# A change to a kernel

A Trainium2 kernel in Tile for eight cores. Each change is traced through the code before it is run; then its result is given, and at the end why.

## The inputs

From the reference program:

~~~python
D_MODEL = 1024
BATCH = 1
SEQ = 1024
DEPTH = 1
DEC_BATCH = 1
DEC_SEQ = 256
PAST_LEN = 128
N_META = 16
ATTN_WIDTH = 512
HYENA_WIDTH = D_MODEL - ATTN_WIDTH
N_HEADS = 4
QK_NOPE = 128
QK_ROPE = 64
V_HEAD = ATTN_WIDTH // N_HEADS
Q_LORA = 256
KV_LORA = 128
ROPE_BASE = 10000.0
Q_BLOCK = 128
HYENA_ORDER = 2
SHORT_CONV = 3
FILTER_EMB = 33
FILTER_BANDS = (FILTER_EMB - 1) // 2
FILTER_HIDDEN = 64
N_FILTERS = HYENA_ORDER * 2 * HYENA_WIDTH
DECAY_TARGET = 1e-2
FAST_DECAY_PCT = 0.3
SLOW_DECAY_PCT = 1.5
D_FF = 4 * D_MODEL
NORM_EPS = 1e-6
IN_COLS = Q_LORA + KV_LORA + QK_ROPE + (HYENA_ORDER + 1) * HYENA_WIDTH
kernel_name = "hymba_mla_hyena_encoder"
~~~

The reference program's inputs, by name, type and shape, before any split over the cores:

~~~text
x_prompt: bfloat16 [1, 1024, 1024]
x_sample: bfloat16 [1, 256, 1024]
meta_tokens: bfloat16 [16, 1024]
pre_mix_g: bfloat16 [1, 1024]
w_in: bfloat16 [1, 1024, 1984]
q_norm_g: bfloat16 [1, 256]
w_uq: bfloat16 [1, 256, 768]
kv_norm_g: bfloat16 [1, 128]
w_ukv: bfloat16 [1, 128, 1024]
conv_w: bfloat16 [1, 3, 1536]
f_w1: bfloat16 [1, 33, 64]
f_b1: bfloat16 [1, 64]
f_freq: bfloat16 [1, 64]
f_w2: bfloat16 [1, 64, 64]
f_b2: bfloat16 [1, 64]
f_w3: bfloat16 [1, 64, 2048]
f_decay: bfloat16 [1, 2048]
hy_bias: bfloat16 [1, 2, 512]
attn_out_g: bfloat16 [1, 512]
hy_out_g: bfloat16 [1, 512]
w_o: bfloat16 [1, 1024, 1024]
post_mix_g: bfloat16 [1, 1024]
pre_mlp_g: bfloat16 [1, 1024]
w_ff1: bfloat16 [1, 1024, 4096]
w_ff2: bfloat16 [1, 4096, 1024]
post_mlp_g: bfloat16 [1, 1024]
~~~

## The kernel

This version passes the check below. Parts that the changes do not touch are left out, as marked.

~~~python
import numpy as np
from concourse import mybir
import concourse.bass as bass
from concourse.replica_groups import get_cc_xor_peer_info
F32, BF, F16 = mybir.dt.float32, mybir.dt.bfloat16, mybir.dt.float16
ACT = mybir.ActivationFunctionType
OP = mybir.AluOpType
AX = mybir.AxisListType
GROUP = [list(range(8))]
EPS = 1e-6
LP, LS = 1040, 272
TP, NTP, TS, NTS = 106, 5, 72, 2
WP, WS = TP * NTP, TS * NTS
# ... lines 14 to 158 left out
    for nm, (n, a, b) in sorted(SIZES.items(), key=lambda kv: (-(kv[1][2] - kv[1][1] >= 6), -kv[1][0])):
        if nm in INSIDE:
# ... lines 161 to 168 left out
    for nm, (host, o) in INSIDE.items():
# ... lines 170 to 174 left out
def _dft(L, T, nt, rows):
    W, H = T * nt, L // 2
# ... lines 177 to 199 left out
def _tables():
# ... lines 201 to 204 left out
    tv = np.zeros((128, 21), np.float32)
    for L, T, nt, o in ((LP, TP, NTP, 0), (LS, TS, NTS, 5)):
# ... lines 207 to 215 left out
    mats = np.concatenate([eye, -eye, fold, dup], 1).astype(np.float16)
    inv = 1.0 / (10000.0 ** (np.arange(0, 64, 2) / 64.0))
    rope = np.zeros((8, 128, 176), np.float32)
    for r in range(8):
        pos = np.concatenate([16 + 128 * r + np.arange(128), 16 + 32 * r + np.arange(32), np.arange(16)])
        ang = pos[None, :] * inv[:, None]
        c, s = np.cos(ang), np.sin(ang)
        rope[r] = np.concatenate([c, c, -s, s], 0)
# ... lines 224 to 229 stand in the diff
    d_dp = nc.inline_tensor(_dft(LP, TP, NTP, 112), name="dft_p")
    d_ds = nc.inline_tensor(np.ascontiguousarray(_dft(LS, TS, NTS, 80).transpose(1, 0, 2, 3)), name="dft_s")
    d_feats = nc.inline_tensor(feats_np, name="feats_c")
    d_tv = nc.inline_tensor(tv_np, name="tv_c")
# ... lines 234 to 240 stand in the diff
    es = ExitStack()
    with es:
        es.enter_context(nc.allow_non_contiguous_dma(reason="strips"))
        es.enter_context(nc.allow_low_precision(reason="16-bit operands"))
        es.enter_context(tc.manual_schedule(engines={mybir.EngineType.PE, mybir.EngineType.Activation, mybir.EngineType.DVE, mybir.EngineType.Pool, mybir.EngineType.SP}))
        cst = es.enter_context(tc.sbuf_pool(name="cst", bufs=1))
        rot = es.enter_context(tc.sbuf_pool(name="rot", bufs=2))
        rot_ln = es.enter_context(tc.sbuf_pool(name="rotln", bufs=2))
        rl = es.enter_context(tc.sbuf_pool(name="rl", bufs=3))
        ps1 = es.enter_context(tc.psum_pool(name="ps1", bufs=4))
        ps2 = es.enter_context(tc.psum_pool(name="ps2", bufs=2))
# ... lines 252 to 254 left out
        def TL(shape, dt, name, first=True):
            if name in made:
                return made[name]
            n = (2 if dt != F32 else 4) * int(np.prod(shape[1:]))
            assert n <= SIZES[name][0], (name, n)
# ... lines 260 to 268 stand in the diff
            tc.add_manual_dep(inst.ins, other.ins.name, SYNC_DEP, reason="load order")
        def bulk(out, in_, gate=None):
            i_ = sync.dma_start(out=out, in_=in_)
            if len(chain) >= 3:
                after(i_, chain[-3])
            if gate is not None:
                after(i_, gate)
            chain.append(i_)
            return i_
        mats = cst.tile([128, 512], F16, name="mats")
        I16, NI16, FM, DUP = (mats[:, 128 * i:128 * (i + 1)] for i in range(4))
        ones = cst.tile([128, 512], BF, name="ones")
# ... lines 281 to 283 left out
        xo1 = TL([128, 1024], BF, name="xo1")
        xo2 = TL([48, 1024], BF, name="xo2")
        vecF = TL([3, 128], BF, name="vecF")
        vecA = TL([8, 128], BF, name="vecA")
        vecK = TL([3, 128], BF, name="vecK")
        vecB = TL([11, 128], BF, name="vecB")
        vecC = TL([32, 128], BF, name="vecC")
        tv = TL([128, 21], F32, name="tv")
        ft = TL([33, 2, WP + WS], F16, name="ft")
        fw1 = TL([33, 64], BF, name="fw1")
        fw2 = TL([128, 128], BF, name="fw2")
        fw3 = TL([128, 4, 64], BF, name="fw3")
        dcr = TL([1, 4, 64], BF, name="dcr")
        wc = TL([128, 8, 512], BF, name="wc")
        rope = TL([128, 176], F32, name="rope")
        wu = TL([128, 8, 3, 64], BF, name="wu")
        vrow = {}
        def rows(q, tile_, base, lst):
            rowi = 0
            for nm, n in lst:
                q.dma_start(out=tile_[rowi:rowi + n, :], in_=ins[nm][0].rearrange("(k p) -> k p", p=128))
                vrow[nm] = base + rowi
                rowi += n
        sync.dma_start(out=xo1[:], in_=ins["x_prompt"][0, :, :])
        act.dma_start(out=mats[:], in_=d_mats[:, :])
        rows(act, vecA, 0, (("pre_mix_g", 8),))
# ... lines 310 to 347 stand in the diff
            b_ = bank()
            mm(b_[:, 0:n], src[:, :], I16[0:n, 0:n])
            dve.tensor_copy(dst, b_[:, 0:n])
        def V(nm, i=0, n=1):
            return vt[:, vrow[nm] + i:vrow[nm] + i + n]
        def warm(n):
            b_ = bank()
            for _ in range(n):
                mm(b_[:, :], ones[:, 0:128], ones[:, :])
        def colnorm(dst, sq_parts, n, dim):
            b_ = bank()
            for i, sp in enumerate(sq_parts):
                mm(b_[:, 0:n], ones[:, 0:128], sp, start=i == 0, stop=i == len(sq_parts) - 1)
            ms = rot_ln.tile([128, 176], F32, name="lg")
            act.activation(ms[:, 0:n], b_[:, 0:n], ACT.Ln, scale=1.0 / dim, bias=epsT[:, 0:1])
            act.activation(dst, ms[:, 0:n], ACT.Exp, scale=-0.5)
        def rstd(dst, src, P, dim):
            ms = rot.tile([128, 1], F32, name="ms")
            act.activation(ms[0:P, :], src, ACT.Ln, scale=1.0 / dim, bias=epsT[0:P, 0:1])
            act.activation(dst, ms[0:P, :], ACT.Exp, scale=-0.5)
        def adv(gen, n=1):
            for _ in range(n):
                if next(gen, gen) is gen:
# ... lines 371 to 383 stand in the diff
                    nd = need.get(id(g_))
# ... lines 385 to 402 stand in the diff
                    continue
                if out[0] == "need":
                    need[id(g_)] = out[1]
                    continue
# ... lines 407 to 427 stand in the diff
        kva = TL([128, 8, 2, 160], F16, name="kva")
        for lo, hi in ((0, 2), (1042, 1046), (1318, 1320)):
            dve.memset(aT[:, :, lo:hi], 0.0)
        CF = WP + WS
        MAGIC = 12582912.0
# ... lines 433 to 441 stand in the diff
            act.activation(junk[0:P, :], xt[0:P, :], ACT.Square, accum_out=ss[0:P, :])
            rs = rot.tile([128, 1], F32, name="rs")
            rstd(rs[0:P, :], ss[0:P, :], P, 1024)
            return rs
        def xscale(xt, P, c0, rs):
            dg = rot.tile([128, 128], F16, name="dg")
            dve.tensor_scalar(dg[0:P, 0:P], I16[0:P, 0:P], rs[0:P, :], None, OP.mult)
            for kk in range(2):
# ... lines 450 to 497 stand in the diff
                mm(ck[:, m * 176:(m + 1) * 176], wc[:, k, 256 + m * 128:384 + m * 128], aown[:, k, :], start=k == 0, stop=k == 7)
        pieces = []
        for lo in (0, 337):
            b = bank()
            mm(b[:, 0:337], fw2[:, :], hid1[:, lo:lo + 337])
# ... lines 503 to 558 stand in the diff
            for hf in (0, 4):
                bulk(w1[k][:, hf:hf + 4, :], ins["w_ff1"][0, hf * 128:(hf + 4) * 128, 512 * k:512 * (k + 1)].rearrange("(k p) c -> p k c", p=128), gate=gate)
        xA, xB = TL([128, 512], BF, name="xA"), TL([128, 512], BF, name="xB")
        xS = TL([128, 256], BF, name="xS")
        gmP, glP = TL([128, 512], BF, name="gmP"), TL([128, 512], BF, name="glP")
        gmS, glS = TL([128, 256], BF, name="gmS"), TL([128, 256], BF, name="glS")
        def late_rows():
# ... lines 566 to 570 left out
            for j in range(4):
                for tl, nm in ((gmS, "post_mix_g"), (glS, "post_mlp_g")):
                    sync.dma_start(out=tl[32 * j:32 * (j + 1), :], in_=ins[nm][:, 256 * j:256 * (j + 1)].to_broadcast([32, 256]))
                sync.dma_start(out=xS[32 * j:32 * (j + 1), :], in_=ins["x_sample"][0, :, 256 * j:256 * (j + 1)])
        KP = TL([128, 2, 2, WP], F32, name="KP")
        KS = TL([128, 2, 2, WS], F32, name="KS")
        cbs = {}
# ... lines 578 to 590 stand in the diff
                eng.memset(tq[0:1, 0, 0, o_, 1, :], 0.0)
            sd = TL([T, 2, 2, nt, 2, 64], F16, name="sd%d" % L)
            cb = TL([T, 4, nt, 2, 64], F16, name="cb%d" % L)
            for ab in range(2):
                f_, g_ = tq[:, ab, :, :, 0, :], tq[:, ab, :, :, 1, :]
                eng.tensor_tensor(sd[:, 0, ab], f_, g_, OP.add)
                eng.tensor_tensor(sd[:, 1, ab], f_, g_, OP.subtract)
            fl = lambda a: a.rearrange("p i o c -> p (i o c)")
            for ty in range(2):
                eng.tensor_tensor(fl(cb[:, 2 * ty]), fl(sd[:, ty, 0]), fl(sd[:, ty, 1]), OP.add if ty == 0 else OP.subtract)
                eng.tensor_tensor(fl(cb[:, 2 * ty + 1]), fl(sd[:, ty, 0]), fl(sd[:, ty, 1]), OP.subtract if ty == 0 else OP.add)
            cbs[L] = cb
            yield 0.0, (("dve", 3.0),) if nt > 2 else (("pool", 4.0),), key
        def get(nch):
            return dbl()[:] if nch == 2 else bank()[:].unsqueeze(1)
        def spectra(o_, T, nt, W, D, K, L):
            yield "need", "cb%d" % L
            cb = cbs[L]
            nch = 2 if W > 512 else 1
            cw_ = W // nch
            for ri in range(2):
                t = get(nch)
                for c in range(nch):
                    for i in range(nt):
                        mm(t[0:64, c, 0:cw_], cb[:, 2 * ri, i, o_, :], D[0:T, ri, i, c * cw_:(c + 1) * cw_], start=i == 0, stop=i == nt - 1)
                        mm(t[64:128, c, 0:cw_], cb[:, 2 * ri + 1, i, o_, :], D[0:T, 2 + ri, i, c * cw_:(c + 1) * cw_], start=i == 0, stop=i == nt - 1)
                act.mul(K[:, o_, ri, :].rearrange("p (c w) -> p c w", c=nch), t[:, 0:nch, 0:cw_], 1.0 / L)
                pool.tensor_scalar(K[0:64, o_, ri, 0:1], K[0:64, o_, ri, 0:1], 0.5, None, OP.mult)
                busy("act", 0.65 if nch == 2 else 0.35)
                yield 0.27 * nt if nch == 2 else 0.15, (), ("K%s%d" % ("p" if nch == 2 else "s", o_) if ri else None)
        qa = TL([128, 4, 160], F16, name="qa")
        qr = TL([128, 4, 160], F16, name="qr")
        def queries():
# ... lines 624 to 662 left out
        Z = TL([128, 3, CU], F16, name="Z")
        pool.memset(Z[:, :, 0:1], 0.0)
        pool.memset(Z[:, :, CU - 1:CU], 0.0)
        def uproj(g):
            t = dbl()
            for c in range(2):
                w_ = 266
                for k in range(8):
                    a0 = 1 + c * w_
                    mm(t[0:64, c, 0:w_], wu[:, k, g, :], aT[:, k, a0:a0 + w_], start=k == 0, stop=k == 7)
                    b0 = 1043 - c * w_
                    mm(t[64:128, c, 0:w_], wu[:, k, g, :], aT[:, k, b0:b0 - w_:-1], start=k == 0, stop=k == 7)
            act.copy(U[:, g, 0:532].rearrange("p (c w) -> p c w", c=2), t[:, :, 0:266])
            yield 2.2, (("act", 0.7),)
            b = bank()
            for k in range(8):
                mm(b[0:64, 0:146], wu[:, k, g, :], aT[:, k, SB_:SB_ + 146], start=k == 0, stop=k == 7)
                b0 = SB_ + 274
# ... lines 681 to 686 stand in the diff
                    mm(t[:, c, 0:265], dgc[:, 3 * j + g, :], U[:, g, 265 * c + j:265 * c + j + 265], start=j == 0, stop=j == 2)
            dve.tensor_copy(Z[:, g, 1:1 + WP].rearrange("p (c w) -> p c w", c=2), t[:, :, 0:265])
            pool.memset(Z[64:128, g, 1:2], 0.0)
            yield 0.85, (("dve", 0.7),), "zp%d" % g
            b = bank()
            for j in range(3):
                mm(b[:, 0:WS], dgc[:, 3 * j + g, :], U[:, g, SOFF + j:SOFF + j + WS], start=j == 0, stop=j == 2)
            dve.tensor_copy(Z[:, g, SOFF + 1:SOFF + 1 + WS], b[:, 0:WS])
            pool.memset(Z[64:128, g, SOFF + 1:SOFF + 2], 0.0)
            yield 0.25, (("dve", 0.3),), "zs%d" % g
        def hyena(T, nt, W, D, K, base, sfx):
# ... lines 698 to 702 left out
            for o_ in range(2):
                gate = Z[:, o_, base:base + W]
# ... lines 705 to 740 left out
                for c in range(nch):
                    sl = slice(c * cw_, (c + 1) * cw_)
                    for i in range(nt):
                        st, sp = i == 0, i == nt - 1
                        mm(t[0:64, c, 0:cw_], YT[:, 0, i, 0:64], D[0:T, 0, i, sl], start=st, stop=False)
                        mm(t[64:128, c, 0:cw_], YT[:, 0, i, 64:128], D[0:T, 4, i, sl], start=st, stop=False)
                    for i in range(nt):
                        st, sp = i == 0, i == nt - 1
# ... lines 749 to 767 left out
            P, L = (128, LP) if nch == 2 else (32, LS)
            hsd = hsds[sfx]
            b = bank()
            for S in range(8):
                t0 = 16 + P * S
                c0 = t0 if S < 4 else W - 1 - L + t0
# ... lines 774 to 781 left out
        def attention():
# ... lines 783 to 791 left out
            sm = TL([128, 5, 8], F32, name="sm")
# ... lines 793 to 798 left out
            def keys(j0):
                b = bank()
                for j in range(j0, min(10, j0 + 4)):
                    src = kva[:, j, 0, 0:128] if j < 8 else kss[:, (j - 8) * 128:(j - 7) * 128]
                    mm(b[:, (j - j0) * 128:(j - j0 + 1) * 128], src, I16)
                n = min(10, j0 + 4) - j0
                (act.copy if j0 != 4 else dve.tensor_copy)(kvK[:, j0:j0 + n, :].rearrange("p j c -> p (j c)"), b[:, 0:n * 128])
# ... lines 806 to 812 stand in the diff
                    b = bank()
                    mm(b[:], qa[:, h, 0:128], kva[:, 4 * c:4 * c + 4, 0, 0:128], start=True, stop=False)
                    mm(b[:], qr[:, h, 0:128], kva[:, 4 * c:4 * c + 4, 1, 0:128], start=False, stop=True)
                    dve.tensor_reduce(sm[:, h, c:c + 1], b[:], AX.X, OP.max)
                    sc_[h].append(b)
                dve.tensor_scalar(sm[:, h, 0:1], sm[:, h, 0:1], sm[:, h, 1:2], mxm[:, h:h + 1], OP.max, OP.max)
                dve.tensor_scalar(sm[:, h, 1:2], sm[:, h, 0:1], -SCL, None, OP.mult)
                Pt = TL([128, 1040], F16, name="Pt%d" % (h % 2))
                for c in range(2):
# ... lines 822 to 833 stand in the diff
                        mm(b[:, j * 128:(j + 1) * 128], Pt[:, (4 * c + j) * 128:(4 * c + j + 1) * 128], dg[:])
                    (act.copy if c else dve.tensor_copy)(PT[:, 4 * c:4 * c + 4, h, :], b[:].rearrange("p (j q) -> p j q", j=4))
                b = bank()
                mm(b[0:16, 0:128], Pt[:, 1024:1040], dg[:])
                dve.tensor_copy(PTm[:, h, :], b[0:16, 0:128])
            def head(h):
                yield "need", ("att" if h < 2 else "tr%d" % (h - 2))
# ... lines 841 to 851 stand in the diff
            keys(4)
            yield 0.25, (("dve", 0.6),)
            keys(8)
            yield 0.25, (("act", 0.7),)
# ... lines 856 to 877 left out
            dg = rot.tile([128, 128], F16, name="dga")
# ... lines 879 to 909 left out
                dve.scalar_tensor_tensor(mx[:, h, :], oS[:, h, :], V("attn_out_g", h), ro[:], OP.mult, OP.mult)
            yield 0.4, (("act", 0.6), ("dve", 1.2)), "mx"
        def mixhalf():
            yield "need", "mx"
            for nm, P, c0, n in GR:
                mixb[nm] = bank()
                for k in range(4):
                    for j in range(128 // P):
                        mm(mixb[nm][P * j:P * (j + 1), 0:n], mx[:, k, c0:c0 + P], wo[:, k, j * n:(j + 1) * n], start=k == 0, stop=False)
                yield 1.0, ()
        GR = (("A", 64, 0, 512), ("B", 64, 64, 512), ("S", 32, 128, 256))
# ... lines 921 to 929 stand in the diff
                yield "need", key
            load_w1(0)
            load_w1(1)
            late_rows()
            for k in (2, 3, 4):
                load_w1(k)
            yield 0.0, ()
# ... lines 937 to 945 stand in the diff
        def hys():
            yield from hyena(TS, NTS, WS, dsm, KS, SOFF + 1, "s")
            yield "need", "hsdp"
            send("s")
            yield 0.0, ()
        def then(*gens):
            for g_ in gens:
                yield from g_
        def guarded(key, gen):
            yield "need", key
            yield from gen
        def at(t, gen):
            yield "at", t
# ... lines 959 to 981 stand in the diff
            st = rot.tile([128, 2], F32, name="hst")
            hq = act.activation(junk[0:P], hrcs[sfx][:], ACT.Square, accum_out=st[0:P, 0:1])
            hst.append(st)
        for k in (5, 6, 7):
# ... lines 986 to 990 left out
        for (P, c0, hrc), st in zip(((128, 0, hrcs["p"]), (32, 128, hrcs["s"])), hst):
            rstd(st[0:P, 1:2], st[0:P, 0:1], P, 512)
            dg = rot.tile([128, 128], F16, name="hdg")
# ... lines 994 to 1017 left out
        for nm, P, c0, n in GR:
            proj(lambda k: wo[:, k, :], mx, range(4, 8), P, c0, n, mixb[nm], 0, 7)
        for nm, P, c0, n in GR:
            ssq[nm] = square(mixb[nm][:, 0:n], n)
            yg[nm] = TL([128, n], F32, name="yg" + nm)
            dve.tensor_tensor(yg[nm][:], mixb[nm][:, 0:n], (gmS if nm == "S" else gmP)[:], OP.mult)
        for nm, P, c0, n in GR:
# ... lines 1025 to 1028 left out
        for nm, P, c0, n in GR:
            hbf[nm] = TL([128, n], BF, name="hb" + nm)
            dve.scalar_tensor_tensor(hbf[nm][:], yg[nm][:], rs_[nm][:, 0:1], xg[nm][:], OP.mult, OP.add)
        for nm, P, c0, n in GR:
            nt = n // 128
# ... lines 1034 to 1061 left out
        for step, lo in enumerate(range(0, 32, 3)):
# ... lines 1063 to 1084 left out
            dve.scalar_tensor_tensor(zgs[nm][:], ys[nm][:, 0:n], qv[nm], (glS if nm == "S" else glP)[:], OP.mult, OP.mult)
            yield
        def emit(cc, gi, nm, P, c0, n):
# ... lines 1088 to 1092 left out
            o_ = TL([128, n], BF, name="oSm" if nm == "S" else "o" + nm)
            dve.scalar_tensor_tensor(o_[:], zgs[nm][:], rs[:, 0:1], hres[nm][:], OP.mult, OP.add)
            for arm in tc.SwitchCoreId([mybir.EngineType.Pool], n=128):
                r = arm.logical % 8
                to = get_cc_xor_peer_info(arm.logical, r, node_id_4=arm.node_id_4)
                cc.remote_dma(gat[nm][:, r, :], o_[:], remote_sem=cc.sems[gi], pid=to.peer_pid,
                              routing_id=to.peer_routing_id, dma_engine_mask=to.peer_dma_mask)
                if r == 0:
                    tot = sum(bin(get_cc_xor_peer_info(arm.logical ^ q, q, node_id_4=arm.node_id_4).peer_dma_mask).count("1") for q in range(8))
                    cc.wait_inc(cc.sems[gi], tot, acquire=[gat[nm][:]])
        def store(nm, P, c0, n):
            for j in range(128 // P):
                if nm == "S":
                    dst = outs[1][0].rearrange("(r t) (j c) -> j t r c", r=8, j=4)[j]
                else:
                    dst = outs[0][0].rearrange("(r ab t) (j c) -> ab j t r c", r=8, ab=2, j=2)[0 if nm == "A" else 1, j]
                (act if j % 2 and nm == "S" else sync).dma_start(out=dst, in_=gat[nm][P * j:P * (j + 1), :, :])
        with tc.collective(replica_groups=GROUP, shared_outs=[gat[nm][:] for nm in ("A", "B", "S")], sems=3) as cc:
# ... lines 1111 to 1119 left out
        for g_ in GR:
            store(*g_)
~~~

## The check

Each version is built for the chip and then run in the instruction-level simulator with its race detector on. The run must end, and the outputs must be finite and agree with the reference within bounds. A version can fail by a data race, a semaphore race, a deadlock, NaN or inf, wrong values, a read of memory that it has not written, or a refusal by the build. The simulator fills memory that was never written with NaN and refuses most reads of bytes that still belong to an earlier tile. Tile gives a tile its slot at its first write; tiles of one tag take their slots in the order in which the code first writes them, while other ready work may be reordered; a deadlock over slots is found when the kernel is built.

## Change 1, to the kernel above

~~~diff
--- before.py
+++ after.py
@@ -224,6 +224,84 @@
     q = np.arange(128)
     pats = np.concatenate([(q[:, None] % m == q[None, :] % m) for m in (64, 32)], 1).astype(np.float32)
     return feats, tv, mats, rope, pats
+def _span(a):
+    (ps, pn), rest = a.ap[0], a.ap[1:]
+    p0, f0 = divmod(a.offset, ps) if ps else (0, a.offset)
+    lo = f0 + sum(min(0, st * (n - 1)) for st, n in rest)
+    hi = f0 + sum(max(0, st * (n - 1)) for st, n in rest) + 1
+    return p0, p0 + pn, lo, hi
+class _Model:
+    def __init__(self):
+        self.clk = {"pe": 0.0, "act": 0.0, "dve": 0.0, "pool": 0.0}
+        self.writes, self.reads, self.avail, self.slots = {}, {}, {}, {}
+        self.last = 0.0
+    def slot(self, kind, n, name):
+        q = self.slots.setdefault(kind, [])
+        if len(q) >= n:
+            self.avail[name] = self.released(q[-n])
+        q.append(name)
+    def released(self, name):
+        return max([r[4] for r in self.reads.get(name, [])] + [w[4] for w in self.writes.get(name, [])] + [0.0])
+    def free(self, kind, n):
+        q = self.slots.get(kind, [])
+        return self.released(q[-n]) if len(q) >= n else 0.0
+    def land(self, a, t):
+        self.writes.setdefault(a.name, []).append((*_span(a), t, "dma"))
+    def run(self, eng, outs, ins, cost):
+        t = self.clk[eng]
+        for group, tables in ((ins, (self.writes,)), (outs, (self.writes, self.reads))):
+            for a in group:
+                p0, p1, lo, hi = _span(a)
+                t = max(t, self.avail.get(a.name, 0.0))
+                for table in tables:
+                    for q0, q1, l2, h2, e, who in table.get(a.name, ()):
+                        if q0 < p1 and p0 < q1 and l2 < hi and lo < h2:
+                            t = max(t, e + (0.0 if who == eng == "pe" else 0.06 if who == eng else 0.13))
+        end = t + cost
+        self.clk[eng] = end
+        for a in ins:
+            self.reads.setdefault(a.name, []).append((*_span(a), end, eng))
+        for a in outs:
+            sp = _span(a)
+            inside = lambda r: sp[0] <= r[0] and r[1] <= sp[1] and sp[2] <= r[2] and r[3] <= sp[3]
+            for table in (self.writes, self.reads):
+                table[a.name] = [r for r in table.get(a.name, ()) if not inside(r)]
+            self.writes[a.name].append((*sp, end, eng))
+        if eng != "pe":
+            self.last = max(self.last, end)
+        return end
+class _Engine:
+    MODELLED = {"matmul", "activation", "copy", "mul", "tensor_copy", "tensor_tensor", "tensor_scalar", "scalar_tensor_tensor", "tensor_reduce", "reciprocal", "memset"}
+    def __init__(self, real, name, model):
+        self.real, self.nm, self.model = real, name, model
+    def __getattr__(self, op):
+        f = getattr(self.real, op)
+        if op not in self.MODELLED:
+            return f
+        def call(*args, **kw):
+            aps = [a for a in args if isinstance(a, bass.AP)]
+            outs, ins = aps[:1], aps[1:]
+            for k_, a in kw.items():
+                if isinstance(a, bass.AP):
+                    (outs if k_ in ("out", "accum_out") else ins).append(a)
+            cols = int(np.prod([n for st, n in outs[0].ap[1:]])) if op != "tensor_reduce" else int(np.prod([n for st, n in ins[0].ap[1:]]))
+            if self.nm == "pe":
+                rate = 2000.0
+                if outs[0].ap[0][1] <= 32:
+                    rate *= 4
+                elif outs[0].ap[0][1] <= 64 or ins[0].ap[0][1] <= 64:
+                    rate *= 2
+                cost = max(cols, 32) / rate * (4 if ins[0].dtype == F32 else 1)
+            elif self.nm == "act":
+                cost = (0.05 if op in ("copy", "mul") else 0.16) + 0.00083 * cols + (0.09 if len(outs) > 1 else 0)
+            else:
+                wide = any(a.dtype == F32 for a in outs + ins if a.ap[1:] and int(np.prod([n for st, n in a.ap[1:]])) > 1)
+                cost = 0.06 + cols * (0.00105 if wide else 0.00053)
+                if self.nm == "pool":
+                    cost = 0.1 + cols * 0.0014
+            self.model.run(self.nm, outs, ins, cost)
+            return f(*args, **kw)
+        return call
 def kernel(tc, ins, outs):
     nc = tc.nc
     feats_np, tv_np, mats_np, rope_np, pats_np = _tables()
@@ -234,7 +312,9 @@
     d_mats = nc.inline_tensor(mats_np, name="mats_c")
     d_rope = nc.inline_tensor(rope_np, name="rope_c")
     d_pats = nc.inline_tensor(pats_np, name="pats_c")
-    sync, act, dve, pool, pe = nc.sync, nc.scalar, nc.vector, nc.gpsimd, nc.tensor
+    sync = nc.sync
+    model = _Model()
+    act, dve, pool, pe = (_Engine(e, n_, model) for e, n_ in ((nc.scalar, "act"), (nc.vector, "dve"), (nc.gpsimd, "pool"), (nc.tensor, "pe")))
     def mm(out, lhsT, rhs, start=True, stop=True, skip=False):
         return pe.matmul(out, lhsT, rhs, start=start, stop=stop, skip_group_check=skip)
     from contextlib import ExitStack
@@ -260,9 +340,13 @@
             made[name] = big.tile(shape, dt, name=name, tag=name, offset=offs[name])
             return made[name]
         def bank():
-            return ps1.tile([128, 512], F32, name="bk", tag="bk")
+            t = ps1.tile([128, 512], F32, name="bk", tag="bk")
+            model.slot("b", 4, t[:].name)
+            return t
         def dbl():
-            return ps2.tile([128, 2, 512], F32, name="db", tag="db")
+            t = ps2.tile([128, 2, 512], F32, name="db", tag="db")
+            model.slot("d", 2, t[:].name)
+            return t
         SYNC_DEP = mybir.DependencyInfo(mybir.DependencyClass.Sync, mybir.DependencyReason.DATA)
         chain = []
         def after(inst, other):
@@ -310,38 +394,38 @@
         sync.dma_start(out=xo2[0:32, :], in_=ins["x_sample"][0, :, :])
         sync.dma_start(out=xo2[32:48, :], in_=ins["meta_tokens"][:, :])
         dve.memset(fw2[:], 0.0)
-        for hf in (0, 4):
+        def load_wc(hf):
             sync.dma_start(out=wc[:, hf:hf + 4, 0:448], in_=ins["w_in"][0, hf * 128:(hf + 4) * 128, 0:448].rearrange("(k p) c -> p k c", p=128))
+        load_wc(0)
         pid = sync.partition_id()
         sync.dma_start(out=dcr[:], in_=ins["f_decay"][:, :].rearrange("k (q c) -> k q c", q=4)[:, :, bass.ds(pid * 64, 64)])
         def load_wu(g):
             sync.dma_start(out=wu[:, :, g, :],
                            in_=ins["w_in"][0, :, 448 + 512 * g:448 + 512 * (g + 1)].rearrange("(k p) c -> p k c", p=128)[:, :, bass.ds(pid * 64, 64)])
         load_wu(2)
-        for hf in (0, 64):
-            sync.dma_start(out=fw3[hf:hf + 64, :, :],
-                           in_=ins["f_w3"][0].rearrange("k (q c) -> k q c", q=4)[:, :, bass.ds(pid * 64, 64)])
-        cw = ins["conv_w"][0].rearrange("j (g c) -> j g c", g=3)
-        vrow["conv"] = 11
-        sync.dma_start(out=vecB[0:9, 0:64], in_=ins["conv_w"][0].rearrange("j (g c) -> (j g) c", g=3)[:, bass.ds(pid * 64, 64)])
-        for j in range(3):
-            sync.dma_start(out=vecB[3 * j:3 * j + 3, 64:128], in_=cw[2 - j, :, bass.ds(pid * 64, 64)])
-        sync.dma_start(out=vecB[9:11, :].rearrange("o (r c) -> o r c", r=2), in_=ins["hy_bias"][0].unsqueeze(1).to_broadcast([2, 2, 64]))
-        vrow["hyb"] = 20
-        sync.dma_start(out=rope[:], in_=d_rope[bass.ds(pid, 1), :, :].rearrange("a p c -> (a p) c"))
-        for g in (0, 1):
-            load_wu(g)
+        load_wc(4)
+        vrow["conv"], vrow["hyb"] = 11, 20
+        def strips(gate):
+            cw = ins["conv_w"][0].rearrange("j (g c) -> j g c", g=3)
+            after(sync.dma_start(out=vecB[0:9, 0:64], in_=ins["conv_w"][0].rearrange("j (g c) -> (j g) c", g=3)[:, bass.ds(pid * 64, 64)]), gate)
+            for j in range(3):
+                sync.dma_start(out=vecB[3 * j:3 * j + 3, 64:128], in_=cw[2 - j, :, bass.ds(pid * 64, 64)])
+            sync.dma_start(out=vecB[9:11, :].rearrange("o (r c) -> o r c", r=2), in_=ins["hy_bias"][0].unsqueeze(1).to_broadcast([2, 2, 64]))
+            load_wu(0)
+            for hf in (0, 64):
+                sync.dma_start(out=fw3[hf:hf + 64, :, :],
+                               in_=ins["f_w3"][0].rearrange("k (q c) -> k q c", q=4)[:, :, bass.ds(pid * 64, 64)])
+            load_wu(1)
+            sync.dma_start(out=rope[:], in_=d_rope[bass.ds(pid, 1), :, :].rearrange("a p c -> (a p) c"))
         def pool_loads():
+            pool.dma_start(out=tv[:], in_=d_tv[:, :])
             pool.dma_start(out=fw1[:], in_=ins["f_w1"][0])
-            pool.dma_start(out=ft[:], in_=d_feats[:, :, :])
             for i, nm in enumerate(("f_b1", "f_freq", "f_b2")):
                 pool.dma_start(out=vecF[i:i + 1, :].rearrange("p (r c) -> p r c", r=2), in_=ins[nm][:, :].unsqueeze(1).to_broadcast([1, 2, 64]))
+            pool.dma_start(out=ft[:], in_=d_feats[:, :, :])
             for hf in (0, 64):
                 pool.dma_start(out=fw2[hf:hf + 64, hf:hf + 64], in_=ins["f_w2"][0])
-            pool.dma_start(out=tv[:], in_=d_tv[:, :])
-            pool.dma_start(out=vecK[0:2, :], in_=ins["q_norm_g"][0].rearrange("(k p) -> k p", p=128))
-            pool.dma_start(out=vecK[2:3, :], in_=ins["kv_norm_g"][0].rearrange("(k p) -> k p", p=128))
-            vrow["q_norm_g"], vrow["kv_norm_g"] = 8, 10
+        vrow["q_norm_g"], vrow["kv_norm_g"] = 8, 10
         vt = cst.tile([128, 64], F32, name="vt")
         vtF = cst.tile([128, 4], F32, name="vtF")
         def flip(dst, src, n):
@@ -371,13 +455,17 @@
                     return False
             return True
         streams = []
-        clock = {"pe": 13.2, "act": 13.5, "dve": 13.5, "pool": 14.0}
         flags = {}
         def busy(eng, d):
-            clock[eng] = max(clock[eng], clock["pe"]) + d
+            pass
+        kinds = {}
+        def uses(kind, gen):
+            kinds[id(gen)] = kind
+            return gen
         def run_streams():
             ready = {}
             need = {}
+            clk = model.clk
             while streams:
                 best = None
                 for g_ in streams:
@@ -385,18 +473,21 @@
                     if nd is not None and nd not in flags:
                         continue
                     r = max(ready.get(id(g_), 0.0), flags.get(nd, 0.0) if nd is not None else 0.0)
-                    if r <= clock["pe"]:
+                    for kd in kinds.get(id(g_), ""):
+                        r = max(r, model.free(kd, 4 if kd == "b" else 2) + 0.13)
+                    if r <= clk["pe"] + 0.15:
                         best = (r, g_)
                         break
                     if best is None or r < best[0]:
                         best = (r, g_)
                 r, g_ = best
-                if r > clock["pe"]:
-                    gap = r - clock["pe"]
-                    if gap > 0.8:
-                        warm(int((gap - 0.4) / 0.27))
-                    clock["pe"] = r
+                if r > clk["pe"]:
+                    gap = r - clk["pe"]
+                    if gap > 1.0:
+                        warm(int((gap - 0.5) / 0.27))
+                    clk["pe"] = max(clk["pe"], r)
                 need.pop(id(g_), None)
+                model.last = 0.0
                 out = next(g_, None)
                 if out is None:
                     streams.remove(g_)
@@ -407,21 +498,16 @@
                 if out[0] == "at":
                     ready[id(g_)] = out[1]
                     continue
-                clock["pe"] += out[0]
-                end = clock["pe"]
-                for eng, d in out[1]:
-                    clock[eng] = max(clock[eng], end) + d
-                    end = clock[eng] + 0.1
-                ready[id(g_)] = end + 0.1
+                end = max(model.last, clk["pe"] if out[0] else 0.0) + 0.13
+                ready[id(g_)] = model.last + 0.13
                 if len(out) > 2 and out[2]:
-                    flags[out[2]] = end + 0.1
+                    flags[out[2]] = end
         TABLES = "natural_log_exp_and_others"
         act.preload_act_table_set(TABLES)
         scr = cst.tile([128, 8, 8], BF, name="scr")
         with tc.collective(replica_groups=GROUP, shared_outs=[scr[:]], sems=1) as cc:
             n0 = cc.remote_dma_broadcast_einops(scr[:], ones[:, 0:8], remote_sem=cc.sems[0], repeat="R p c -> S p R c")
             cc.wait_inc(cc.sems[0], n0, acquire=[scr[:]])
-        pool_loads()
         warm(8)
         aown = TL([128, 8, 176], F16, name="aown")
         aT = TL([128, 8, 1320], F16, name="aT")
@@ -433,9 +519,12 @@
         fpar = cst.tile([128, 3], F32, name="fpar")
         fy = TL([128, CF], F32, name="fy")
         fr = TL([128, CF], F32, name="fr")
+        for tl_, tm in ((xo1, 1.7), (xo2, 3.0), (vecA, 2.4), (mats, 2.0), (wc, 6.7), (dcr, 5.0)):
+            model.land(tl_[:], tm)
         ec = es.enter_context(ExitStack())
         aTp, aTs = aT[:, :, 18:1042], aT[:, :, SB_ + 17:SB_ + 273]
-        cc = ec.enter_context(tc.collective(replica_groups=GROUP, shared_outs=[aTp, aTs, kva[:]], sems=2))
+        cc = ec.enter_context(tc.collective(replica_groups=GROUP, shared_outs=[aTp, aTs, kva[:]], sems=3))
+        pool_loads()
         def xnorm(xt, P):
             junk = rot.tile([128, 1024], BF, name="junk")
             ss = rot.tile([128, 1], F32, name="ss")
@@ -450,48 +539,55 @@
                 b = bank()
                 for k in range(4):
                     mm(b[:, k * P:(k + 1) * P], xt[0:P, (kk * 4 + k) * 128:(kk * 4 + k + 1) * 128], dg[0:P, 0:P])
-                dve.tensor_tensor(aown[:, kk * 4:kk * 4 + 4, c0:c0 + P], b[:, 0:4 * P].rearrange("p (k t) -> p k t", k=4),
-                                  V("pre_mix_g", kk * 4, 4).unsqueeze(2).to_broadcast([128, 4, P]), OP.mult)
+                i_ = dve.tensor_tensor(aown[:, kk * 4:kk * 4 + 4, c0:c0 + P], b[:, 0:4 * P].rearrange("p (k t) -> p k t", k=4),
+                                       V("pre_mix_g", kk * 4, 4).unsqueeze(2).to_broadcast([128, 4, P]), OP.mult)
+            return i_
         rsP = xnorm(xo1, 128)
         flip(vt[:, 0:8], vecA, 8)
         xscale(xo1, 128, 0, rsP)
         n1 = cc.remote_dma_broadcast_einops(aTp, aown[:, :, 0:128], remote_sem=cc.sems[0], repeat="R p k t -> S p k (R t)")
         rsS = xnorm(xo2, 48)
+        own = xscale(xo2, 48, 128, rsS)
+        n2 = cc.remote_dma_broadcast_einops(aTs, aown[:, :, 128:160], remote_sem=cc.sems[1], repeat="R p k t -> S p k (R t)")
+        pool.tensor_copy(wc[:, :, 448:480], wc[:, :, 416:448])
+        pool.tensor_copy(wc[:, :, 480:512], wc[:, :, 384:416])
+        for i, (nm, n_) in enumerate((("q_norm_g", 2), ("kv_norm_g", 1))):
+            pool.dma_start(out=vecK[2 * i:2 * i + n_, :], in_=ins[nm][0].rearrange("(k p) -> k p", p=128))
+        strips(own)
+        def wrap_in(pieces, bias):
+            for pt, lo, n in pieces:
+                act.activation(fy[:, lo:lo + n], pt, ACT.Identity, scale=fpar[:, 0:1], bias=bias)
+        def wrap():
+            dve.tensor_scalar(fr[:], fy[:], MAGIC, MAGIC, OP.add, OP.subtract)
+            dve.tensor_tensor(fy[:], fy[:], fr[:], OP.subtract)
+        adc = TL([128, 256], F32, name="adc")
+        dcP = TL([TP, NTP, 2, 256], F16, name="dcP")
+        dcS = TL([TS, NTS, 2, 256], F16, name="dcS")
+        def decay(dst, T, o, i):
+            for ab in range(2):
+                bias = tv[0:T, 14 + o + i:15 + o + i] if ab else 0.0
+                act.activation(dst[:, i, ab, :], adc[0:T, :], ACT.Exp, scale=tv[0:T, 7 * ab + o + i:7 * ab + o + i + 1], bias=bias)
+        b = bank()
+        mm(b[:, 0:256], ones[0:1, 0:128], dcr[:].rearrange("a q c -> a (q c)"))
+        act.activation(adc[:], b[:, 0:256], ACT.Abs)
+        decay(dcP, TP, 0, 0)
+        decay(dcP, TP, 0, 1)
         flip(vtF[:, 0:3], vecF, 3)
+        dve.tensor_scalar(fpar[:, 0:1], vtF[:, 1:2], 1.0 / (2 * np.pi), None, OP.mult)
+        dve.tensor_scalar(fpar[:, 1:3], vtF[:, 0:3:2], fpar[:, 0:1], None, OP.mult)
         pieces = []
         for lo in (0, 337):
             b = bank()
             mm(b[0:64, 0:337], fw1[:, :], ft[:, 0, lo:lo + 337])
             mm(b[64:128, 0:337], fw1[:, :], ft[:, 1, lo:lo + 337])
             pieces.append((b[:, 0:337], lo, 337))
-        xscale(xo2, 48, 128, rsS)
-        n2 = cc.remote_dma_broadcast_einops(aTs, aown[:, :, 128:160], remote_sem=cc.sems[0], repeat="R p k t -> S p k (R t)")
-        pool.tensor_copy(wc[:, :, 448:480], wc[:, :, 416:448])
-        pool.tensor_copy(wc[:, :, 480:512], wc[:, :, 384:416])
-        def wrap_in(pieces, bias):
-            for pt, lo, n in pieces:
-                act.activation(fy[:, lo:lo + n], pt, ACT.Identity, scale=fpar[:, 0:1], bias=bias)
-        def wrap():
-            dve.tensor_scalar(fr[:], fy[:], MAGIC, MAGIC, OP.add, OP.subtract)
-            dve.tensor_tensor(fy[:], fy[:], fr[:], OP.subtract)
-        dve.tensor_scalar(fpar[:, 0:1], vtF[:, 1:2], 1.0 / (2 * np.pi), None, OP.mult)
-        dve.tensor_scalar(fpar[:, 1:3], vtF[:, 0:3:2], fpar[:, 0:1], None, OP.mult)
         wrap_in(pieces, fpar[:, 1:2])
         wrap()
         dve.tensor_copy(aT[:, :, 2:18], aown[:, :, 160:176])
         dve.tensor_copy(aT[:, :, SB_ + 1:SB_ + 17], aown[:, :, 160:176])
-        b = bank()
-        mm(b[:, 0:256], ones[0:1, 0:128], dcr[:].rearrange("a q c -> a (q c)"))
-        adc = TL([128, 256], F32, name="adc")
-        act.activation(adc[:], b[:, 0:256], ACT.Abs)
+        decay(dcP, TP, 0, 2)
         hid1 = TL([128, CF], F16, name="hid1")
         act.activation(hid1[:], fy[:], ACT.Sin, scale=6.283184)
-        dcP = TL([TP, NTP, 2, 256], F16, name="dcP")
-        dcS = TL([TS, NTS, 2, 256], F16, name="dcS")
-        def decay(dst, T, o, i):
-            for ab in range(2):
-                bias = tv[0:T, 14 + o + i:15 + o + i] if ab else 0.0
-                act.activation(dst[:, i, ab, :], adc[0:T, :], ACT.Exp, scale=tv[0:T, 7 * ab + o + i:7 * ab + o + i + 1], bias=bias)
         ck = bank()
         for m in range(2):
             for k in range(8):
@@ -503,56 +599,78 @@
             pieces.append((b[:, 0:337], lo, 337))
         wrap_in(pieces, fpar[:, 2:3])
         wrap()
-        hid2 = TL([128, CF], F16, name="hid2")
-        act.activation(hid2[:], fy[:], ACT.Sin, scale=6.283184)
-        act.preload_act_table_set(TABLES)
         cq = bank()
         for m in range(2):
             for k in range(8):
                 mm(cq[:, m * 160:(m + 1) * 160], wc[:, k, m * 128:(m + 1) * 128], aown[:, k, 0:160], start=k == 0, stop=k == 7)
+        hid2 = TL([128, CF], F16, name="hid2")
+        act.activation(hid2[:], fy[:], ACT.Sin, scale=6.283184)
+        act.preload_act_table_set(TABLES)
         sq2 = TL([128, 176], BF, name="sq2")
         act.activation(sq2[:], ck[:, 0:176], ACT.Square)
-        flip(vt[:, 8:11], vecK, 3)
-        flip(vt[:, 11:22], vecB, 11)
-        dgc = TL([128, 9, 128], F16, name="dgc")
-        dgb = TL([128, 2, 128], F16, name="dgb")
+        sq1 = TL([128, 2, 160], BF, name="sq1")
+        act.activation(sq1[:].rearrange("p m t -> p (m t)"), cq[:, 0:320], ACT.Square)
+        cc.wait_inc(cc.sems[0], n1, acquire=[aTp])
+        cc.wait_inc(cc.sems[1], n2, acquire=[aTs])
         rq = TL([128, 160], F32, name="rq")
         rk = TL([128, 176], F32, name="rk")
         kvo = TL([128, 2, 176], F16, name="kvo")
-        colnorm(rk[:], [sq2[:]], 176, 128)
-        dve.tensor_tensor(kvo[:, 1, :], ck[:, 176:352], rope[:], OP.mult)
-        k_done = dve.scalar_tensor_tensor(kvo[:, 0, :], ck[:, 0:176], V("kv_norm_g"), rk[:], OP.mult, OP.mult)
-        n3 = cc.remote_dma_broadcast_einops(kva[:], kvo[:, :, 0:160], remote_sem=cc.sems[1], repeat="R p a t -> S p R a t")
-        sq1 = TL([128, 2, 160], BF, name="sq1")
-        act.activation(sq1[:].rearrange("p m t -> p (m t)"), cq[:, 0:320], ACT.Square)
-        colnorm(rq[:], [sq1[:, 0, :], sq1[:, 1, :]], 160, 256)
-        for q in (2, 5, 8, 0, 3, 6, 1, 4, 7):
-            dve.tensor_scalar(dgc[:, q, :], I16, V("conv", q), None, OP.mult)
         cqn = TL([128, 2, 160], F16, name="cqn")
-        for m in range(2):
-            dve.scalar_tensor_tensor(cqn[:, m, :], cq[:, m * 160:(m + 1) * 160], V("q_norm_g", m), rq[:], OP.mult, OP.mult)
-        for o_ in range(2):
-            dve.tensor_scalar(dgb[:, o_, :], I16, V("hyb", o_), None, OP.mult)
-        rows(pool, vecC, 22, (("attn_out_g", 4), ("hy_out_g", 4), ("post_mix_g", 8), ("pre_mlp_g", 8), ("post_mlp_g", 8)))
+        dgc = TL([128, 9, 128], F16, name="dgc")
+        dgb = TL([128, 2, 128], F16, name="dgb")
         pats = cst.tile([128, 256], F32, name="pats")
-        pool.dma_start(out=pats[:], in_=d_pats[:, :])
-        cc.wait_inc(cc.sems[0], n1 + n2, acquire=[aTp, aTs])
-        cc.wait_inc(cc.sems[1], n3, acquire=[kva[:]])
-        ec.close()
+        def latents():
+            yield "at", 15.2
+            flip(vt[:, 8:11], vecK, 3)
+            flip(vt[:, 11:22], vecB, 11)
+            for q in (2, 5, 8):
+                dve.tensor_scalar(dgc[:, q, :], I16, V("conv", q), None, OP.mult)
+            yield 0.1, (), "dgc2"
+            colnorm(rk[:], [sq2[:]], 176, 128)
+            dve.tensor_tensor(kvo[:, 1, :], ck[:, 176:352], rope[:], OP.mult)
+            colnorm(rq[:], [sq1[:, 0, :], sq1[:, 1, :]], 160, 256)
+            k_done = dve.scalar_tensor_tensor(kvo[:, 0, :], ck[:, 0:176], V("kv_norm_g"), rk[:], OP.mult, OP.mult)
+            n3 = cc.remote_dma_broadcast_einops(kva[:], kvo[:, :, 0:160], remote_sem=cc.sems[2], repeat="R p a t -> S p R a t")
+            loads(k_done)
+            for m in range(2):
+                dve.scalar_tensor_tensor(cqn[:, m, :], cq[:, m * 160:(m + 1) * 160], V("q_norm_g", m), rq[:], OP.mult, OP.mult)
+            yield 0.1, (), "cqn"
+            decay(dcP, TP, 0, 3)
+            decay(dcP, TP, 0, 4)
+            for q in (0, 3, 6, 1, 4, 7):
+                dve.tensor_scalar(dgc[:, q, :], I16, V("conv", q), None, OP.mult)
+            for o_ in range(2):
+                dve.tensor_scalar(dgb[:, o_, :], I16, V("hyb", o_), None, OP.mult)
+            yield 0.0, (), "dgc0"
+            flags["dgc1"] = flags["dgc0"]
+            rows(pool, vecC, 22, (("attn_out_g", 4), ("hy_out_g", 4), ("post_mix_g", 8), ("pre_mlp_g", 8), ("post_mlp_g", 8)))
+            pool.dma_start(out=pats[:], in_=d_pats[:, :])
+            for i in range(2):
+                decay(dcS, TS, 5, i)
+            yield "at", 21.0
+            cc.wait_inc(cc.sems[2], n3, acquire=[kva[:]])
+            ec.close()
+            e2x.append(es.enter_context(ExitStack()))
+            e2x.append(e2x[0].enter_context(cs))
+            yield 0.0, (), "E1"
+        e2x = []
         dp = TL([112, 6, NTP, WP], F16, name="dp")
         dsm = TL([80, 6, NTS, WS], F16, name="dsm")
         wq = TL([128, 2, 768], BF, name="wq")
         wkv = TL([128, 1024], BF, name="wkv")
-        bulk(wq[:], ins["w_uq"][0].rearrange("(k p) c -> p k c", p=128), gate=k_done)
-        bulk(wkv[:], ins["w_ukv"][0])
-        for q in (0, 2, 1, 3):
-            bulk(dp[:, q], d_dp[q])
-        bulk(dsm[:], d_ds[:, :, :, :])
-        for q in (4, 5):
-            bulk(dp[:, q], d_dp[q])
         wo = TL([128, 8, 1024], BF, name="wo")
-        for k in range(0, 8, 2):
-            bulk(wo[:, k:k + 2, :], ins["w_o"][0, k * 128:(k + 2) * 128, :].rearrange("(k p) c -> p k c", p=128))
+        def loads(gate):
+            bulk(dp[:, 0], d_dp[0], gate=gate)
+            bulk(dp[:, 2], d_dp[2])
+            bulk(wq[:], ins["w_uq"][0].rearrange("(k p) c -> p k c", p=128))
+            bulk(wkv[:], ins["w_ukv"][0])
+            for q in (1, 3):
+                bulk(dp[:, q], d_dp[q])
+            bulk(dsm[:], d_ds[:, :, :, :])
+            for q in (4, 5):
+                bulk(dp[:, q], d_dp[q])
+            for k in range(0, 8, 2):
+                bulk(wo[:, k:k + 2, :], ins["w_o"][0, k * 128:(k + 2) * 128, :].rearrange("(k p) c -> p k c", p=128))
         w1 = [None] * 8
         def load_w1(k, gate=None):
             w1[k] = TL([128, 8, 512], BF, name="w1_%d" % k)
@@ -578,13 +696,13 @@
         def taps(nm, dcs, T, nt, off, do, L, key):
             tap = TL([T, 2, nt, 256], F16, name=nm)
             for i in range(nt):
-                decay(dcs, T, do, i)
                 t = dbl()
                 for ab in range(2):
                     mm(t[0:T, ab, 0:256], hid2[64 * ab:64 * ab + 64, off + T * i:off + T * (i + 1)],
                        fw3[64 * ab:64 * ab + 64, :, :].rearrange("k q c -> k (q c)"))
                 dve.tensor_tensor(tap[:, :, i, :], t[0:T, :, 0:256], dcs[:, i], OP.mult)
-                yield 0.2, (("act", 0.9), ("dve", 0.65))
+                model.last = 0.0
+                yield 0.2, ()
             eng = dve if nt > 2 else pool
             tq = tap[:].rearrange("p ab i (o d c) -> p ab i o d c", o=2, d=2)
             for o_ in range(2):
@@ -681,6 +799,7 @@
                 mm(b[64:128, 0:146], wu[:, k, g, :], aT[:, k, b0:b0 - 146:-1], start=k == 0, stop=k == 7)
             dve.tensor_copy(U[:, g, 532:678], b[:, 0:146])
             yield 0.6, (("dve", 0.3),)
+            yield "need", "dgc%d" % g
             t = dbl()
             for c in range(2):
                 for j in range(3):
@@ -806,7 +925,7 @@
                 if j0 == 8:
                     mm(b[0:16, 256:384], kvo[:, 0, 160:176], I16)
                     act.copy(kvM[:], b[0:16, 256:384])
-            Pts, sc_ = {}, {}
+            Pts, sc_, dgs = {}, {}, {}
             def scores(h):
                 sc_[h] = []
                 for c in range(2):
@@ -822,12 +941,14 @@
                     act.activation(Pt[:, 512 * c:512 * (c + 1)], sc_[h][c][:], ACT.Exp, scale=SCL, bias=sm[:, h, 1:2], accum_out=sm[:, h, 2 + c:3 + c])
                 act.activation(Pt[:, 1024:1040], smeta[:, h, :], ACT.Exp, scale=SCL, bias=sm[:, h, 1:2], accum_out=sm[:, h, 4:5])
                 Pts[h] = Pt
+            def norms(h):
+                dve.tensor_scalar(sm[:, h, 2:3], sm[:, h, 2:3], sm[:, h, 3:4], sm[:, h, 4:5], OP.add, OP.add)
+                dve.reciprocal(sm[:, h, 5:6], sm[:, h, 2:3])
+                dgs[h] = rl.tile([128, 128], F16, name="dga")
+                dve.tensor_scalar(dgs[h][:], I16, sm[:, h, 5:6], None, OP.mult)
             def trans(h):
                 Pt = Pts[h]
-                dve.tensor_scalar(sm[:, h, 2:3], sm[:, h, 2:3], sm[:, h, 3:4], sm[:, h, 4:5], OP.add, OP.add)
-                dve.reciprocal(sm[:, h, 5:6], sm[:, h, 2:3])
-                dg = rot.tile([128, 128], F16, name="dga")
-                dve.tensor_scalar(dg[:], I16, sm[:, h, 5:6], None, OP.mult)
+                dg = dgs[h]
                 for c in range(2):
                     b = bank()
                     for j in range(4):
@@ -841,11 +962,13 @@
                 scores(h)
                 busy("dve", 1.3)
                 yield 1.05, (("act", 1.7),), "sc%d" % h
+                norms(h)
+                yield 0.0, ()
                 trans(h)
                 busy("act", 0.6)
                 yield 0.65, (("dve", 1.0),), "tr%d" % h
             for h in range(4):
-                streams.append(head(h))
+                streams.append(uses("b", head(h)))
             yield 0.1, (("dve", 0.4),), "att"
             keys(0)
             yield 0.25, (("act", 0.6),)
@@ -921,9 +1044,11 @@
         args_p = (TP, NTP, WP, dp, KP, LP)
         args_s = (TS, NTS, WS, dsm, KS, LS)
         def att_all():
-            yield "at", 18.5
+            yield "need", "cqn"
+            yield "at", 20.5
+            yield from queries()
             flip(vt[:, 22:54], vecC, 32)
-            yield from queries()
+            yield "need", "E1"
             yield from attention()
         def weights():
             for key in ("zs0", "zs1", "zs2", "cb%d" % LS):
@@ -937,9 +1062,11 @@
         cs = tc.collective(replica_groups=GROUP, shared_outs=[hrcs["p"][:], hrcs["s"][:]], sems=2)
         sends = {}
         def send(sfx):
+            e2 = e2x[1]
             sends[sfx] = e2.remote_dma_broadcast_einops(hrcs[sfx][:], hsds[sfx][:], remote_sem=e2.sems[0 if sfx == "p" else 1],
                                                         rearrange="R p S c -> S p R c")
         def hyp():
+            yield "at", 21.0
             yield from hyena(TP, NTP, WP, dp, KP, 1, "p")
             send("p")
             yield 0.0, ()
@@ -959,23 +1086,23 @@
             yield from gen
         streams.extend([
             weights(),
-            uproj(2),
-            then(taps("tapP", dcP, TP, NTP, 0, 0, LP, "cb%d" % LP), taps("tapS", dcS, TS, NTS, WP, 5, LS, "cb%d" % LS)),
-            at(24.5, spectra(0, *args_p)),
-            hyp(),
-            uproj(0),
-            then(spectra(1, *args_p), uproj(1)),
-            hys(),
-            at(26.5, then(spectra(0, *args_s), spectra(1, *args_s))),
-            att_all(),
+            at(12.6, uproj(2)),
+            latents(),
+            at(15.0, uses("d", then(taps("tapP", dcP, TP, NTP, 0, 0, LP, "cb%d" % LP), taps("tapS", dcS, TS, NTS, WP, 5, LS, "cb%d" % LS)))),
+            uses("d", spectra(0, *args_p)),
+            uses("d", hyp()),
+            at(15.0, uproj(0)),
+            then(at(15.0, uproj(1)), uses("d", spectra(1, *args_p))),
+            uses("b", hys()),
+            uses("b", at(26.5, then(spectra(0, *args_s), spectra(1, *args_s)))),
+            uses("b", att_all()),
             mixhalf(),
         ])
-        e2x = es.enter_context(ExitStack())
-        e2 = e2x.enter_context(cs)
         run_streams()
+        e2 = e2x[1]
         e2.wait_inc(e2.sems[0], sends["p"], acquire=[hrcs["p"][:]])
         e2.wait_inc(e2.sems[1], sends["s"], acquire=[hrcs["s"][:]])
-        e2x.close()
+        e2x[0].close()
         hst = []
         for P, sfx in ((128, "p"), (32, "s")):
             junk = TL([128, 8, 64], BF, name="hj" + sfx)
~~~

### Trace

1. The hunks in order.
   - `_span`, `_Model` and `_Engine`: a trace-time clock model. It wraps act, dve, pool and pe and emits nothing itself.
   - `bank` and `dbl`: register tiles with the model (4 and 2 slots).
   - Loads: reordered. vecB, rope, fw3 and part of wu go into `strips`, vecK moves later, and `pool_loads` moves after the collective opens.
   - `run_streams`: uses the model's times. `uses(kind, gen)` adds a PSUM-slot gate.
   - First collective: 3 semaphores instead of 2.
   - Decay: `dcP` blocks 0, 1 and 2 are written in the preamble. Blocks 3 and 4 and all of `dcS` move into a new stream, `latents`.
   - `taps`: loses its own `decay` call and sets `model.last = 0.0`.
   - `uproj`: gains a need on `dgc%d`.
   - Attention: `norms` is split from `trans`, and `dga` comes from `rl`.
   - `e2` is entered inside `latents`. The stream list is regrouped.

2. Semaphores. n1 goes on sems[0], n2 on sems[1], n3 on sems[2], each with its own `wait_inc` for its own total. The first two waits are traced before n3 is sent. Could that block peers? Every core sends n1 and n2 before those waits, so no cycle follows. `send` reads `e2x[1]`, filled by the last step of `latents`; hyena must first have cb and the spectra, and attention needs "E1".

3. PSUM slots. ck and cq stay open until `latents` reads them after `colnorm`. The old code had ck, two pieces and cq open and then wrote flip tiles before ck's last read, so a free slot is taken, not strictly the oldest. Two bank slots remain for the uproj and flip tiles, whose readers are traced in the same chunk. This closes.

4. `norms`. `rl` has three buffers. Heads 2 and 3 need "tr0" and "tr1", so at most three `dga` tiles are open. This closes.

5. `dgc`. `latents` writes q = 2, 5, 8 and flags "dgc2". Then it writes 0, 3, 6, 1, 4, 7 and flags "dgc0", with "dgc1" set on the next resume. The conv reads `3 * j + g` behind `yield "need", "dgc%d" % g`. This closes.

6. `dcP`. `tap` reads `dcs[:, i]` for i = 0..4 in `dve.tensor_tensor(tap[:, :, i, :], t[0:T, :, 0:256], dcs[:, i], OP.mult)`. Preamble lines write `decay(dcP, TP, 0, 0)`, 1 and 2. The only writers of blocks 3 and 4 are `decay(dcP, TP, 0, 3)` and `decay(dcP, TP, 0, 4)`, in `latents` after its "cqn" yield. `taps` has no need on "cqn" or any other flag. Does the scheduler always trace those decays before tap 3?

7. What holds `taps` back? Its list entry is `at(15.0, uses("d", then(...)))`. `uses` stores `kinds[id(gen)]` for the inner `then` generator. The loop looks up `kinds.get(id(g_), "")`, where `g_` is the outer `at` generator. The ids differ, so no slot gate applies. Each tap then sets `model.last = 0.0`, so `ready[id(g_)] = model.last + 0.13` is 0.13. After 15.0 this stream is always ready while tapP's taps last, and yields only to ready streams ahead of it: weights, uproj(2) and `latents`.

8. Model times at the end of the preamble, from the cost formulas.
   - First Sin ends about 11.3. The fw2 matmuls end near 11.8 and cq near 13.1 on PE.
   - The wrap ends near 14.35 on DVE. The second Sin ends near 15.2, sq2 near 15.5 and sq1 near 15.9 on ACT.

9. First trips of `run_streams`.
   - uproj(2), part 1: 32 matmuls of 266 columns at 4000, 2.13, so PE reaches 15.2. The ACT copy ends 16.4, ready 16.55.
   - `latents` at 15.2: flips and three dgc writes. PE about 15.5, DVE 16.25, ready about 16.4.
   - tap 0: PE 15.7, DVE until 16.85 (512 fp32 columns, 0.6).
   - Threshold 15.8 excludes both earlier streams, so tap 1 is taken. Its slot waits for 16.4, PE 16.55, DVE 17.45.

10. Middle trips.
   - uproj(2), part 2 is ready: PE 17.1, DVE 17.66, ready about 17.8.
   - `latents`, second chunk: PE 17.4. Two Ln/Exp pairs take ACT to about 18.7 and the two cqn writes take DVE to about 19.3, so it becomes ready at about 19.4.
   - Threshold about 17.5: uproj(2) at 17.8 and `latents` at 19.4 are both late. tap 2 is taken, PE about 17.5.
   - Threshold about 17.66: tap 3 is taken. It reads `dcP[:, 3]`, and `decay(dcP, TP, 0, 3)` has not yet been traced.

11. Is this a rounding matter? If uproj(2) is ready first, its conv costs about 0.8, PE reaches about 18.3 and tap 2 about 18.5. The limit for `latents` is still about 19.25, so tap 3 again comes first. On that path only a gap of more than about 0.75 in the opposite direction would turn it. A dependency tracker sees a read first and a later write, so it orders the decay after the read and does not supply the value.

12. `dcS` has the same shape. Its decay is in the next `latents` chunk, and tapS has no need on it. The long DVE tail of tapP (sd and cb) delays tapS, so it is likelier to hold; it comes later in any case.

13. Other moved reads. vecC is loaded in `latents` after "dgc0" and flipped by `att_all` after `queries`, with no need on the load. The body of `queries` is left out, so that order is not settled. The offset table for overlaid tiles is also left out, so earlier first writes of U or dcS cannot be checked against it.

14. Weighing. The tap 3 read of block 3 is fixed at trace time, the same on every schedule, and precedes the doubts about `dcS` and vecC. The partitions and columns `dcP[:, 3]` have no writer before that read. The bytes hold the simulator's NaN or an earlier tile's data, so the forecast is a read of unwritten memory, which might also be reported as NaN further on.

Verdict before the run: it reads memory that it has not written, or goes out of bounds (chance of passing: 14 in 100).

### Result

The version read memory that it had not written, or went out of bounds.

~~~text
concourse.bass_interp.WorkerFailure: Worker process crashed during simulation: 1 (exit code 1), 2 (exit code 1), 3 (exit code 1), 4 (exit code 1), 5 (exit code 1), 6 (exit code 1), 7 (exit code 1), 8 (exit code 1)
Worker 1 raised RuntimeError: Attempt to read data for sbuf tensor dcP_249 (id: 45) accessed memory that's uninitialized
(The other workers' errors are in this exception's `raised`, and on stderr.)
~~~

## Trying a fix

Steps 6 and 10 found it: the unwritten dcP_249 in worker 1's message is block 3, read by tap 3 before latents writes it. taps must wait for the flag behind those decays. Steps 12 and 13 name the same unguarded order for dcS and vecC, mended too.

~~~diff
--- before.py
+++ after.py
@@ -648,4 +648,5 @@
             for i in range(2):
                 decay(dcS, TS, 5, i)
+            yield 0.0, (), "dcS"
             yield "at", 21.0
             cc.wait_inc(cc.sems[2], n3, acquire=[kva[:]])
@@ -697,4 +698,6 @@
             tap = TL([T, 2, nt, 256], F16, name=nm)
             for i in range(nt):
+                if i == (3 if nt > 2 else 0):
+                    yield "need", ("dgc0" if nt > 2 else "dcS")
                 t = dbl()
                 for ab in range(2):
@@ -1048,6 +1051,6 @@
             yield "at", 20.5
             yield from queries()
+            yield "need", "E1"
             flip(vt[:, 22:54], vecC, 32)
-            yield "need", "E1"
             yield from attention()
         def weights():
~~~

Flag "dgc0" is set only after the decays of blocks 3 and 4 are traced, "dcS" only after both dcS blocks, and "E1" only after the vecC load. latents waits for nothing that taps or att_all supplies, and taps holds no PSUM tile at the new yield, so no cycle arises. The remaining risk is a second fault behind the first: the left-out offset table may not suit the new order of first writes. Chance of passing: 66 in 100.

The patched version passed the check.

The pass confirms that the missing order was the fault; the patched version was not run on a chip. "is block 3" goes too far: the message names no block, and block 3 is only likely. The patch cures. It orders somewhat more than the fault needs: "dgc0" also puts six `dgc` and two `dgb` writes ahead of taps 3 and 4. The "dcS" and `vecC` hunks were not tested alone. `send` still reads `e2x[1]` with no need on "E1" in `hyp`.

## Why change 1 failed

The rule, from the code of `run_streams`: generator resume order sets program order, and a later write cannot feed an earlier read. Before the change `decay(dcs, T, do, i)`, just above each tap's matmuls, wrote the block first. A chip would be harmed too, by the code's order: tap 3 would be multiplied by whatever bytes stood there, giving wrong filters (not run).

The trace in hindsight. Steps 6 to 10 decided it; the slot times in 9 and 10 recount, with tap 3 picked at a threshold near 17.6 against 19.4. Tap 4 is less sure: by the model's costs uproj(2) turns ready just too late to come before it; its conv, waiting for tap 2's slot, would have let `latents` write block 4 first. Two side remarks are false. Step 1, "First collective: 3 semaphores instead of 2": the first is the `scr` one with `sems=1`; the second goes from 2 to 3. Step 3, "ck, two pieces and cq open": `wrap_in(pieces, fpar[:, 2:3])` reads the pieces before `cq = bank()`, so at the flips only ck and cq have readers to come; its slot conclusion still follows, since the first flip tile is the fourth bank after `ck`, `ck`'s last read needs that flip's result, and the old kernel passed with four slots. Step 2's order of `send` after "E1" rested on unprinted hyena lines. Step 12's `dcS` doubt is not settled by the message; the patched version removes it through the "dcS" flag. Step 13 rested on left-out lines; the patched version flips `vecC` only after "E1".

To carry over. When a producer is moved out of a consumer's loop into another generator of a trace-time scheduler, check for every index that the write is sure to be traced before the read, for instance by a flag that is set after the write and needed before the read. Modelled ready times give no such assurance.
